# A change to a kernel

A Trainium2 kernel in raw Bass. Each change is traced through the code before it is run; then its result is given, and at the end why.

## The inputs

From the reference program:

~~~python
D_MODEL = 1024
BATCH = 1
SEQ = 1024
DEPTH = 1
DEC_BATCH = 8
DEC_SEQ = 4
PAST_LEN = 1024
PAGE_SIZE = 128
N_HEADS = 8
HEAD_DIM = 64
KV_HEADS = 4
ATT_WIDTH = N_HEADS * HEAD_DIM
IDX_HEADS = 8
IDX_DIM = 64
TOPK_MAX = 256
Q_BLOCK = 128
HG_HEADS = 4
HG_KDIM = 128
HG_VDIM = 128
HG_KWIDTH = HG_HEADS * HG_KDIM
HG_VWIDTH = HG_HEADS * HG_VDIM
HG_CHUNK = 64
D_FF = 2816
ROPE_THETA = 10000.0
NORM_EPS = 1e-6
_SEGMENTS = (ATT_WIDTH, KV_HEADS * HEAD_DIM, KV_HEADS * HEAD_DIM,
             IDX_HEADS * IDX_DIM, IDX_DIM, IDX_HEADS,
             HG_KWIDTH, HG_KWIDTH, HG_VWIDTH, HG_VWIDTH,
             D_MODEL, D_MODEL)
IN_COLS = sum(_SEGMENTS)
kernel_name = 'hybrid_dsa_hgrn2_macaron_step'
F32 = jnp.float32
~~~

The reference program's inputs, by name, type and shape:

~~~text
x_prompt: float32 [1, 1024, 1024]
x_sample: float32 [8, 4, 1024]
cache_k: float32 [1, 80, 128, 4, 64]
cache_v: float32 [1, 80, 128, 4, 64]
cache_idx_k: float32 [1, 80, 128, 64]
state_hgrn: float32 [1, 8, 4, 128, 128]
page_table: int32 [8, 8]
hg_lower_bound: float32 [2, 512]
ffn1_norm: float32 [1, 1024]
ffn1_w_gate: float32 [1, 1024, 2816]
ffn1_w_up: float32 [1, 1024, 2816]
ffn1_w_down: float32 [1, 2816, 1024]
mix_norm: float32 [1, 1024]
w_in: float32 [1, 1024, 5704]
q_norm: float32 [1, 64]
k_norm: float32 [1, 64]
hg_norm: float32 [1, 128]
w_branch_attn: float32 [1, 512, 1024]
w_branch_hgrn: float32 [1, 512, 1024]
w_out: float32 [1, 1024, 1024]
ffn2_norm: float32 [1, 1024]
ffn2_w_gate: float32 [1, 1024, 2816]
ffn2_w_up: float32 [1, 1024, 2816]
ffn2_w_down: float32 [1, 2816, 1024]
~~~

## The kernel

This version passes the check below. Parts that the changes do not touch are left out, as marked.

~~~python
import math
from contextlib import ExitStack
import numpy as np
import concourse.bass as bass
from concourse import mybir
from concourse.bass import DynSlice
F32 = mybir.dt.float32
F32R = mybir.dt.float32r
I32 = mybir.dt.int32
ACT = mybir.ActivationFunctionType
ALU = mybir.AluOpType
AX = mybir.AxisListType
P = 128
D = 1024
KD = D // P
SEQ = 1024
TILES = SEQ // P
TT = TILES + 1
DB, DT = 8, 4
NS = DB * DT
T = SEQ + NS
CH = 352
NCH = T // CH
TP = 1152
CHW = 384
CHUNK = [(0, 384), (384, 384), (768, 288)]
# ... lines 27 to 29 left out
EPS = 1e-6
UNIT = 1024
class Scope:
    retired = []
    def __init__(self, nc, tag):
        self.nc, self.tag, self.stack, self.sems, self.cleared = nc, tag, ExitStack(), [], []
        self.blocks = ExitStack()
# ... lines 37 to 41 left out
        for sem in self.cleared:
# ... lines 43 to 46 left out
    def sb(self, name, shape, dt=F32, side=None, align=32):
        return self.stack.enter_context(self.nc.sbuf_tensor(f"{self.tag}_{name}", shape, dt, side=side, align_bytes=align))
    def ps(self, name, shape, dt=F32):
        return self.stack.enter_context(self.nc.psum_tensor(f"{self.tag}_{name}", shape, dt))
    def sem(self, name):
        self.sems.append(self.nc.alloc_semaphore(name=f"{self.tag}_{name}"))
        return self.sems[-1]
# ... lines 54 to 56 left out
        for sem in Scope.retired:
            pool.sem_clear(sem)
        self.cleared = list(Scope.retired)
def split_product(nc, out, w_hi, w_lo, x_hi, x_lo, first, last):
    nc.tensor.matmul(out, w_hi, x_hi, start=first, stop=False)
    nc.tensor.matmul(out, w_hi, x_lo, start=False, stop=False)
    return nc.tensor.matmul(out, w_lo, x_hi, start=False, stop=last)
def idle_products(nc, out, ident, count):
    for _ in range(count):
        nc.tensor.matmul(out, ident[:, :], ident[:, :], start=True, stop=True)
RAW = 3
# ... lines 68 to 107 stand in the diff
        if x_in is not None:
            row_loaded = [s.sem(f"row_loaded{n}") for n in range(3)]
# ... lines 110 to 115 left out
        if y_out is not None:
            row_stored = [s.sem(f"row_stored{n}") for n in range(2)]
# ... lines 118 to 125 stand in the diff
        def size(c):
            return CHUNK[c][1]
        def width(n):
            return P if n < TILES else NS
        def tokens(n):
# ... lines 131 to 136 stand in the diff
            return OUTS_PER * LAST + KD * (c + 1)
        @block.sync
        def _(sp):
            def load(i, u, wait=True):
# ... lines 141 to 147 stand in the diff
                    dst = raw[:, u % RAW, :]
                sp.dma_start(dst, src).then_inc(raw_loaded[u % RAW], 16)
            if x_in is not None:
                xp = x_in[0][0].rearrange("(n p) d -> n p d", p=P)
                xs = x_in[1].rearrange("b t d -> (b t) d")
# ... lines 153 to 169 left out
                if next_gain is not None:
                    sp.dma_start(g[:, :], next_gain).then_inc(gain_in, 16)
# ... lines 172 to 181 stand in the diff
                    load(i, u)
            if x_out is not None:
                for c in range(NCH):
                    sp.wait_ge(down_added, added_through(c))
                    sp.dma_start(x_out[:, :, cols(c)], xT[:, :, cols(c)]).then_inc(x_stored, 16)
# ... lines 187 to 197 left out
        def _(pool):
            s.clear_retired(pool)
            def lo(i, u):
                pool.wait_ge(w_hi_done, 6 * i + u + 1)
                nc.gpsimd.tensor_tensor(wlo[:, u, :], raw[:, u % RAW, :], whi[:, u, :], ALU.subtract).then_inc(w_lo_done, 1)
# ... lines 203 to 214 left out
            if next_gain is not None:
                pool.wait_ge(w_lo_done, 6 * PAIRS)
                for e in range(NCH):
                    acc = total_sq[:, 0:size(e)]
# ... lines 219 to 228 left out
        def _(act):
# ... lines 230 to 241 left out
            def keep_x_low(n):
                act.wait_ge(x_turned, 2 * n + 1)
                nc.scalar.activation(xT[:, 0:HALF, tokens(n)], dn[:, 0, :].rearrange("p (a b) -> p a b", b=P)[:, :, 0:width(n)],
                                     ACT.Copy).then_inc(x_low_kept, 1)
            def keep_y_hi(n):
                for h in range(2):
                    act.wait_ge(y_turned, 2 * n + h + 1)
                    nc.scalar.activation(hhi[:, h * HALF:(h + 1) * HALF, tokens(n)], dn[:, 2 + h, :].rearrange(
                        "p (a b) -> p a b", b=P)[:, :, 0:width(n)], ACT.Copy).then_inc(y_hi_kept, 1)
# ... lines 251 to 274 stand in the diff
                if e >= NCH:
                    act.wait_ge(gu_done, QS * LAST + 2 * c + 2)
                for h in which:
                    act.wait_ge(scaled, 2 * (e - E0) + h + 1)
                    k = slice(h * HALF, (h + 1) * HALF)
                    nc.scalar.activation(hhi[:, k, cols(c)], full[:, k, 0:size(c)], ACT.Copy).then_inc(h_hi_done, 1)
            def hi(i, u):
                if u < 4:
                    if not isinstance(i, int) or i:
# ... lines 284 to 297 stand in the diff
                    row_inverse_root(n)
                    if n:
# ... lines 300 to 311 left out
                for q in range(2):
# ... lines 313 to 319 left out
                        keep_y_hi(n)
                    if q == 1:
# ... lines 322 to 337 stand in the diff
                h_hi(2)
                silu(0, 1)
# ... lines 340 to 384 left out
        def _(dve):
# ... lines 386 to 390 left out
            def newton(r, v, t):
                done(nc.vector.tensor_tensor(t, r, r, ALU.mult))
                done(nc.vector.tensor_tensor(t, t, v, ALU.mult))
                done(nc.vector.tensor_scalar(t, t, -0.5, 1.5, ALU.mult, ALU.add))
                done(nc.vector.tensor_tensor(r, r, t, ALU.mult))
# ... lines 396 to 415 left out
            def keep_y_lo(n):
                for h in range(2):
                    k = slice(h * HALF, (h + 1) * HALF)
                    dve.wait_ge(y_hi_kept, 2 * n + h + 1)
                    nc.vector.tensor_tensor(hlo[:, k, tokens(n)], dn[:, 2 + h, :].rearrange("p (a b) -> p a b", b=P)[
                        :, :, 0:width(n)], hhi[:, k, tokens(n)], ALU.subtract).then_inc(y_lo_kept, 1)
            def lo(u):
                dve.wait_ge(w_hi_done, u + 1)
# ... lines 424 to 450 stand in the diff
                c = e % NCH
                k = slice(h * HALF, (h + 1) * HALF)
                dve.wait_ge(h_hi_done, 2 * (e - E0) + h + 1)
                nc.vector.tensor_tensor(hlo[:, k, cols(c)], full[:, k, 0:size(c)], hhi[:, k, cols(c)], ALU.subtract
# ... lines 455 to 480 left out
            if x_in is not None:
# ... lines 482 to 496 left out
                for q in range(2):
                    product(0, q)
                    for n in range(5 + 2 * q, 7 + 2 * q):
                        row_in(n)
# ... lines 501 to 520 stand in the diff
            for q in range(2, QS):
# ... lines 522 to 580 left out
        def _(pe):
# ... lines 582 to 613 left out
            def sums(e):
                w = size(e % NCH)
                if e >= NCH:
                    pe.wait_ge(gathered, (KD - 1) * (e - E0 + 1))
                    if e > E0:
# ... lines 619 to 631 stand in the diff
                    pe.wait_ge(w_lo_done, 6 * i + 2 * b + 2)
# ... lines 633 to 672 left out
            if x_in is not None:
# ... lines 674 to 679 left out
                turn_y(2)
# ... lines 681 to 689 stand in the diff
                gate_up(0, q)
            for j in range(OUTS_PER):
                down(0, j)
            with pe.Fori(1, LAST) as i:
# ... lines 694 to 727 left out
CW = 256
SROW = P - NS
CHUNKS = [("ki", 1536, 0), ("q", 0, 0), ("v", 768, 0), ("q", 256, 2), ("hv", 2632, 0), ("k", 512, 0), ("hv", 2888, CW),
# ... lines 731 to 736 left out
WS = 4
# ... lines 738 to 743 left out
def token_projections(nc, hhi, hlo, w_in, q_gain, k_gain, cos, sin, ident, qT_d, kT_d, qiT_d, kiT_d, wi_d, hv_d,
# ... lines 745 to 748 left out
    with Scope(nc, "tok") as s:
        raw = s.sb("raw", [P, 2, KD, CW])
        whi = s.sb("whi", [P, WS, KD, CW], F32R)
        wlo = s.sb("wlo", [P, WS, KD, CW], F32R)
        taken = s.sb("taken", [P, 4, CW])
        sq = s.sb("sq", [P, 2, CW])
        var = s.sb("var", [P, 4])
        inv = s.sb("inv", [P, 4])
        root = s.sb("root", [P, 4])
        tmp = s.sb("tmp", [P, 4])
# ... lines 759 to 768 left out
        w_loaded = [s.sem(f"w_loaded{n}") for n in range(2)]
        tables_in, table_in = s.sem("tables_in"), s.sem("table_in")
        w_hi_done, w_lo_done = s.sem("w_hi_done"), s.sem("w_lo_done")
        proj_done, take_done, sq_done = s.sem("proj_done"), s.sem("take_done"), s.sem("sq_done")
        inv_done, root_done = s.sem("inv_done"), s.sem("root_done")
        step, out_done = s.sem("step"), s.sem("out_done")
# ... lines 775 to 797 left out
            def load(c):
                if c >= 2:
                    sp.wait_ge(w_lo_done, c - 1)
                w, at = width(c), CHUNKS[c][1]
                sp.dma_start(raw[:, c % 2, :, 0:w], wv[:, :, at:at + w]).then_inc(w_loaded[c % 2], 16)
# ... lines 803 to 891 left out
            def hi(c):
                w = width(c)
                act.wait_ge(w_loaded[c % 2], 16 * (c // 2) + 16)
                if c >= WS:
                    act.wait_ge(proj_done, STEPS.index((c - WS, TT - 1)) + 1)
                nc.scalar.activation(whi[:, c % WS, :, 0:w], raw[:, c % 2, :, 0:w], ACT.Copy).then_inc(w_hi_done, 1)
# ... lines 898 to 995 left out
SLABS = TILES - 2 + 1
# ... lines 997 to 1223 left out
SECTIONS = [("silu", 1608, 2, 0), ("silu", 3144, 2, 4), ("forget", 2120, 2, 8), ("gate", 3656, 8, 16)]
# ... lines 1225 to 1227 left out
        raw = s.sb("raw", [P, 2, UNIT], align=512)
        whi = s.sb("whi", [P, 2, UNIT], F32R)
        wlo = s.sb("wlo", [P, 2, UNIT], F32R)
# ... lines 1231 to 1238 left out
        gain = s.sb("gain", [P, SLABS], I32)
# ... lines 1240 to 1243 left out
        w_loaded = [s.sem(f"w_loaded{n}") for n in range(2)]
        w_hi_done, w_lo_done = s.sem("w_hi_done"), s.sem("w_lo_done")
# ... lines 1246 to 1253 left out
        def sections(engine, body, peel_last=False):
# ... lines 1255 to 1283 left out
            def body(n, i, pair, first):
                for u in range(2):
                    pool.wait_ge(w_hi_done, 2 * pair + u + 1)
                    nc.gpsimd.tensor_tensor(wlo[:, u, :], raw[:, u, :], whi[:, u, :], ALU.subtract).then_inc(w_lo_done, 1)
# ... lines 1288 to 1290 left out
            def body(n, i, pair, first):
                for u in range(2):
                    pe.wait_ge(w_lo_done, 2 * pair + u + 1)
                    for c in range(NCH):
                        cols, w_c = slice(CHUNK[c][0], CHUNK[c][0] + CHUNK[c][1]), CHUNK[c][1]
                        if not first:
                            pe.wait_ge(proj_read, 6 * pair + 3 * u + c - 5)
                        for k in range(KD):
                            w = slice(k * P, (k + 1) * P)
                            last = split_product(nc, proj[:, u, c, 0:w_c], whi[:, u, w], wlo[:, u, w], hhi[:, k, cols],
                                                 hlo[:, k, cols], k == 0, k == KD - 1)
                        last.then_inc(proj_done, 1)
# ... lines 1303 to 1305 left out
            def hi(u, pair):
                act.wait_ge(w_loaded[u], 16 * pair + 16)
                nc.scalar.activation(whi[:, u, :], raw[:, u, :], ACT.Copy).then_inc(w_hi_done, 1)
# ... lines 1309 to 1382 left out
def attention(nc, mixed_d, masks, pages, first_pages_in, table, qT_d, kT_d, v_prompt, v_sample, cache_k, cache_v, causal, own,
# ... lines 1384 to 1387 left out
    with Scope(nc, "att") as s:
# ... lines 1389 to 1419 left out
        loaded = {n: s.sem(f"{n}_in") for n in names}
# ... lines 1421 to 1431 left out
        mixed, share_done, heads_done, out_turned, out_kept = (s.sem("mixed"), s.sem("share_done"), s.sem("heads_done"),
                                                               s.sem("out_turned"), s.sem("out_kept"))
# ... lines 1434 to 1443 left out
        SCALE = HD ** -0.5
        out_ps = big[:, 4 * 512:5 * 512]
# ... lines 1446 to 1810 left out
UW = SEQ // 2 + NS
def recurrence(nc, mixed_d, feat_d, hv_d, state_in, state_prompt, state_sample, bound, hg_gain, resets, level_masks,
               ident, ones, xT, x_d, x_in, w_raw, load_first):
    RING = 4
    HALF_AT = (0, 4 * HD)
    with Scope(nc, "hg") as s:
# ... lines 1817 to 1834 left out
        S = s.sb("S", [P, 2, P])
# ... lines 1836 to 1839 left out
        sq = s.sb("sq", [P, UW])
        var = s.sb("var", [P, UW])
        root = s.sb("root", [P, UW])
# ... lines 1843 to 1851 left out
        gain = s.sb("gain", [P, 2])
        pairs = s.ps("pairs", [P, RING, 512])
# ... lines 1854 to 1857 left out
        tmp = sq
# ... lines 1859 to 1862 left out
        st_loaded, bound_in, reset_in, masks_in, gain_in, own_in = (s.sem("st_loaded"), s.sem("bound_in"), s.sem("reset_in"),
                                                                     s.sem("masks_in"), s.sem("gain_in"), s.sem("own_in"))
# ... lines 1865 to 1877 left out
        squared, summed, var_ready, logged, rooted, multiplied, factor_ready, root_ready, normed, rec_ready = (
            s.sem("squared"), s.sem("summed"), s.sem("var_ready"), s.sem("logged"), s.sem("rooted"), s.sem("multiplied"),
            s.sem("factor_ready"), s.sem("root_ready"), s.sem("normed"), s.sem("rec_ready"))
# ... lines 1881 to 1933 left out
        ENDS = ((slice(SEQ // 2, SEQ), slice(0, SEQ // 2)), (slice(SEQ, T), slice(SEQ // 2, WIDTH[1])))
# ... lines 1935 to 2021 left out
            def newton(h, u):
                V, w = 2 * h + u, WIDTH[u]
                pool.wait_ge(rooted, V + 1)
                nc.gpsimd.tensor_tensor(tmp[:, 0:w], root[:, 0:w], root[:, 0:w], ALU.mult).then_inc(multiplied, 1)
                pool.wait_ge(multiplied, 2 * V + 1)
                nc.gpsimd.tensor_tensor(tmp[:, 0:w], tmp[:, 0:w], var[:, 0:w], ALU.mult).then_inc(multiplied, 1)
            def refine(h, u):
                V, w = 2 * h + u, WIDTH[u]
                pool.wait_ge(factor_ready, V + 1)
                nc.gpsimd.tensor_tensor(root[:, 0:w], root[:, 0:w], tmp[:, 0:w], ALU.mult).then_inc(root_ready, 1)
# ... lines 2032 to 2104 left out
            def square(h, u):
                V, w = 2 * h + u, WIDTH[u]
                act.wait_ge(o_kept, chunks_through(h, u))
                wait(act, root_ready, V)
                nc.scalar.activation(sq[:, 0:w], oT[:, COLS[u]], ACT.Square, scale=float(P) ** -0.5).then_inc(squared, 1)
# ... lines 2110 to 2114 left out
            def inverse_root(h, u):
                V, w = 2 * h + u, WIDTH[u]
                act.wait_ge(var_ready, V + 1)
                wait(act, normed, V)
                nc.scalar.activation(root[:, 0:w], var[:, 0:w], ACT.Ln).then_inc(logged, 1)
                act.wait_ge(logged, V + 1)
                nc.scalar.activation(root[:, 0:w], root[:, 0:w], ACT.Exp, scale=-0.5).then_inc(rooted, 1)
# ... lines 2122 to 2299 left out
            def variance(h, u):
                V, w = 2 * h + u, WIDTH[u]
                dve.wait_ge(summed, V + 1)
                wait(dve, multiplied, 2 * V)
                if u == 0:
                    v, total = var[:, 0:w], sum_ps[:, 0, 0:w]
                else:
                    v, total = var[:, 0:w].rearrange("p (c t) -> p c t", c=2), sum_ps[:, :, 0:w // 2]
                nc.vector.tensor_scalar(v, total, 1.0 / P, EPS, ALU.mult, ALU.add).then_inc(var_ready, 1)
# ... lines 2309 to 2498 left out
def load_branch_weights(engine, w_attn, w_hgrn, raw, w_loaded, n, u):
    wa = w_attn.rearrange("(G g r d) n -> g d G r n", G=2, g=2, r=2)
    wr = w_hgrn.rearrange("(k p) n -> p k n", p=P)
    halves = raw[:, u, :].rearrange("p (m k f) -> p m k f", m=2, k=4)
    for g in range(2):
        for G in range(2):
# ... lines 2505 to 2522 stand in the diff
        gates_in = [s.sem(f"gates_in{n}") for n in range(2)]
        b_hi_done, b_lo_done = s.sem("b_hi_done"), s.sem("b_lo_done")
        w_hi_done, w_lo_done = s.sem("w_hi_done"), s.sem("w_lo_done")
        mult_done = s.sem("mult_done")
# ... lines 2527 to 2532 stand in the diff
            return x[:, 2 * j:2 * j + 2, c * CH:(c + 1) * CH]
        wo = w_out.rearrange("(k p) n -> p k n", p=P)
        def pairs(engine, body):
            body(0, 0, 0, True)
            with engine.Fori(1, 4) as i:
                body(0, i, i, False)
            with engine.Fori(0, 4) as i:
                body(1, i, i + 4, False)
        @block.sync
        def _(sp):
            def load_part(n):
                c, j = parts[n]
                if n >= RING:
                    sp.wait_ge(b_lo_done, n - RING + 1)
                sp.dma_start(branch[:, n % RING, :, :], part_of(mixed_d.rearrange("b p t -> p b t"), c, j)
                             ).then_inc(branch_in[n % RING], 16)
            def load_gates(i, y, first=False):
                u, c = y // 3, y % 3
# ... lines 2551 to 2557 stand in the diff
            for n in range(8):
# ... lines 2559 to 2564 left out
                load_gates(0, y)
# ... lines 2566 to 2571 stand in the diff
            def body(kind, i, pair, first):
                for u in range(2):
                    if first:
                        continue
                    pool.wait_ge(w_lo_done, 2 * pair + u - 1)
# ... lines 2577 to 2589 stand in the diff
                if n in (0, 5):
                    act.wait_ge(w_loaded[n // 5], 80)
                    hi(n // 5)
            with act.Fori(1, 4) as i:
                for u in range(2):
                    act.wait_ge(w_loaded[u], 80 * i + 80)
                    act.wait_ge(ps_done, 6 * i + 3 * u - 3)
                    hi(u)
            for u in range(2):
# ... lines 2599 to 2609 stand in the diff
                dve.wait_ge(w_hi_done, 2 * pair + u + 1)
                nc.vector.tensor_tensor(wlo[:, u, :], raw[:, u, :], whi[:, u, :], ALU.subtract).then_inc(w_lo_done, 1)
            def gate(i, u, c, first):
                y = 3 * u + c
                e = 6 * i + y
# ... lines 2615 to 2624 stand in the diff
                lo_ = mlo[:, DynSlice(2 * i + u, 1), c * CH:(c + 1) * CH].rearrange("p a t -> p (a t)")
                nc.vector.tensor_copy(hi, both[:, y % 2, :]).then_inc(m_hi_done, 1)
                dve.wait_ge(m_hi_done, e + 1)
                nc.vector.tensor_tensor(lo_, both[:, y % 2, :], hi, ALU.subtract).then_inc(m_lo_done, 1)
            def add(i, u, c):
                y = 3 * u + c
# ... lines 2631 to 2636 stand in the diff
            for n, (c, j) in enumerate(parts):
                dve.wait_ge(b_hi_done, n + 1)
                nc.vector.tensor_tensor(part_of(blo, c, j), branch[:, n % RING, :, :], part_of(bhi, c, j), ALU.subtract
# ... lines 2640 to 2655 left out
            lo(0, 4)
# ... lines 2657 to 2670 stand in the diff
                for u in range(2):
                    pe.wait_ge(w_lo_done, 2 * pair + u + 1)
                    for c in range(NCH):
                        y = 3 * u + c
                        cols = slice(c * CH, (c + 1) * CH)
# ... lines 2676 to 2686 left out
                        else:
# ... lines 2688 to 2691 left out
                            for k in range(KD):
                                w = slice(k * P, (k + 1) * P)
                                last = split_product(nc, out_ps[:, y % 3, 0:CH], whi[:, u, w], wlo[:, u, w],
                                                     mhi[:, k, cols], mlo[:, k, cols], k == 0, k == KD - 1)
                            last.then_inc(out_done, 1)
            idle_products(nc, out_ps[:, 3, 0:P], ident, 14)
            body(0, 0, 0, True)
# ... lines 2699 to 2706 stand in the diff
def build(nc, a, o):
    scratch = {name: nc.dram_tensor(f"scratch_{name}", shape, F32).ap()
               for name, shape in (("qT", (4, P, T)), ("kT", (2, P, T)), ("qiT", (4, P, T)), ("kiT", (1, P, T)),
                                   ("wi", (T, HEADS)), ("hv", (T, HG * P)), ("feat", (FEATS, P, T)), ("mixed", (8, P, T)),
                                   ("x", (P, KD, T)))}
    rows = {n: o[n].rearrange("a b t h d -> (a b t) (h d)") for n in ("k_prompt", "v_prompt", "k_sample", "v_sample")}
# ... lines 2713 to 2715 left out
    with Scope(nc, "core") as s:
        ident = s.sb("ident", [P, P])
        ones = s.sb("ones", [P, P])
        table = s.sb("table", [1, DB * PAGES], I32)
        w_loaded, x_in = [s.sem(f"w_loaded{u}") for u in range(2)], s.sem("x_in")
        values_in = [s.sem(f"values_in{n}") for n in range(SLOTS)]
        idx_pages_in, first_pages_in = s.sem("idx_pages_in"), s.sem("first_pages_in")
        with Scope(nc, "front") as front:
            hhi = front.sb("hhi", [P, KD, TP], F32R, side="right", align=512)
            hlo = front.sb("hlo", [P, KD, TP], F32R, side="right", align=512)
            with Scope(nc, "x1") as x1:
                xT = x1.sb("xT", [P, KD, T], align=512)
                feed_forward(nc, "ff1", xT, hhi, hlo, None, a["ffn1_w_gate"], a["ffn1_w_up"], a["ffn1_w_down"], ident, ones,
                             x_in=(a["x_prompt"], a["x_sample"]), gain_row=a["ffn1_norm"][0], next_gain=a["mix_norm"],
                             constants=a["t_ident"], x_out=scratch["x"])
# ... lines 2731 to 2749 left out
        with Scope(nc, "rear") as rear:
            xT = rear.sb("xT", [P, KD, T], align=512)
            with Scope(nc, "join") as join:
                w_raw = join.sb("w_raw", [P, 2, UNIT], side="right")
                w_attn, w_hgrn = a["w_branch_attn"][0], a["w_branch_hgrn"][0]
                def load_first(engine):
                    for u in range(2):
                        load_branch_weights(engine, w_attn, w_hgrn, w_raw, w_loaded, u, u)
                recurrence(nc, scratch["mixed"], scratch["feat"], scratch["hv"],
                           a["state_hgrn"][0].rearrange("b h k v -> h k b v"),
# ... lines 2760 to 2770 stand in the diff
            for sem in Scope.retired:
                pool.sem_clear(sem)
GAINS = ('mix_norm', 'ffn2_norm')
# ... lines 2774 to 2820 left out
~~~

## The check

Each version is built for the chip and then run in the instruction-level simulator with its race detector on. The run must end, and the outputs must be finite and agree with the reference within bounds. A version can fail by a data race, a semaphore race, a deadlock, NaN or inf, wrong values, a read of memory that it has not written, or a refusal by the build. The simulator fills memory that was never written with NaN and refuses most reads of bytes that still belong to an earlier tile.

## Change 1, to the kernel above

~~~diff
--- before.py
+++ after.py
@@ -68,40 +68,64 @@
 QS = 2 * NCH
 OUTS_PER = NCH * KD
 LOGS = "natural_log_exp_and_others"
+class EndRoom:
+    def __init__(self, scope):
+        self.square_sums = scope.sb("square_sums", [P, T])
+        self.root = self.square_sums[:, 0:CHW]
+        self.branches = scope.sb("branches", [P, 16 * T], F32R, align=512)
+        self.gain = scope.sb("end_gain", [P, KD])
+        weights = self.branches[:, 0:12 * UNIT].rearrange("p (a b) -> p a b", b=UNIT)
+        self.whi, self.wlo = weights[:, 0:6, :], weights[:, 6:12, :]
+        a = self.branches[:, 12 * UNIT:12 * UNIT + 4 * TP].rearrange("p (a b) -> p a b", b=TP)
+        self.ahi, self.alo = a[:, 0:2, :], a[:, 2:4, :]
+        self.loaded, self.gain_in = scope.sem("end_loaded"), scope.sem("end_gain_in")
+        self.w_hi_done, self.w_lo_done = scope.sem("end_hi_done"), scope.sem("end_lo_done")
+def gate_or_up(w_gate, w_up, n, u):
+    return (w_gate, w_up)[u % 2][0].rearrange("(k p) f -> p k f", p=P)[:, :, DynSlice((2 * n + u // 2) * P, P)]
 def feed_forward(nc, tag, xT, hhi, hlo, gain, w_gate, w_up, w_down, ident, ones, x_in=None, gain_row=None, next_gain=None,
-                 y_out=None, constants=None, x_out=None):
+                 y_out=None, constants=None, x_out=None, given=None):
     HALF = KD // 2
     LAST = PAIRS - 1
     E0 = NCH if x_in is not None else 0
+    S0 = NCH if x_in is not None else 1
     with Scope(nc, tag) as s:
         raw = s.sb("raw", [P, RAW, UNIT])
-        whi = s.sb("whi", [P, 6, UNIT], F32R)
-        wlo = s.sb("wlo", [P, 6, UNIT], F32R)
-        ahi = s.sb("ahi", [P, 2, TP], F32R)
-        alo = s.sb("alo", [P, 2, TP], F32R)
+        if given:
+            whi, wlo, ahi, alo, g = given.whi, given.wlo, given.ahi, given.alo, given.gain
+        else:
+            whi = s.sb("whi", [P, 6, UNIT], F32R)
+            wlo = s.sb("wlo", [P, 6, UNIT], F32R)
+            ahi = s.sb("ahi", [P, 2, TP], F32R)
+            alo = s.sb("alo", [P, 2, TP], F32R)
+            g = s.sb("gain", [P, KD])
         act_out = s.sb("silu", [P, 2, CHW])
         prod = s.sb("prod", [P, CHW])
-        room = s.sb("room", [P, 12 * CHW])
-        g = s.sb("gain", [P, KD])
+        room = s.sb("room", [P, (KD + 1 if given else 12) * CHW])
         small = s.sb("small", [P, 4, TT])
         gu = s.ps("gu", [P, 2, 2, 512])
         dn = s.ps("dn", [P, 4, 512])
-        rows = [room[:, n * D:(n + 1) * D] for n in range(3)]
-        gain_rows = room[:, 3 * D:4 * D]
-        junk = room[:, 4 * D:4 * D + D // 2].bitcast(mybir.dt.bfloat16)
-        sq = room[:, 0:2 * CHW].rearrange("p (a b) -> p a b", a=2)
-        full = room[:, 2 * CHW:10 * CHW].rearrange("p (a b) -> p a b", a=KD)
-        var = room[:, 10 * CHW:11 * CHW]
-        root = room[:, 11 * CHW:12 * CHW]
+        if x_in is not None:
+            rows = [room[:, n * D:(n + 1) * D] for n in range(3)]
+            gain_rows = room[:, 3 * D:4 * D]
+            junk = room[:, 4 * D:4 * D + D // 2].bitcast(mybir.dt.bfloat16)
+            sq = room[:, 0:2 * CHW].rearrange("p (a b) -> p a b", a=2)
+            full = room[:, 2 * CHW:10 * CHW].rearrange("p (a b) -> p a b", a=KD)
+            root = room[:, 11 * CHW:12 * CHW]
+        else:
+            full = room[:, 0:KD * CHW].rearrange("p (a b) -> p a b", a=KD)
+            root = room[:, KD * CHW:(KD + 1) * CHW]
         rows_out = [room[:, n * D:(n + 1) * D] for n in range(2)]
         total_sq = raw[:, 0, 0:CHW]
         sumsq, row_var, row_root, row_tmp = (small[:, n, :] for n in range(4))
-        gain_in = s.sem("gain_in")
+        gain_in = given.gain_in if given else s.sem("gain_in")
         squared, summed, var_ready, gathered = s.sem("squared"), s.sem("summed"), s.sem("var_ready"), s.sem("gathered")
         logged, rooted, step, scaled = s.sem("logged"), s.sem("rooted"), s.sem("step"), s.sem("scaled")
         h_hi_done, h_lo_done = s.sem("h_hi_done"), s.sem("h_lo_done")
         raw_loaded = [s.sem(f"raw_loaded{n}") for n in range(RAW)]
-        w_hi_done, w_lo_done = s.sem("w_hi_done"), s.sem("w_lo_done")
+        if given:
+            w_hi_done, w_lo_done = given.w_hi_done, given.w_lo_done
+        else:
+            w_hi_done, w_lo_done = s.sem("w_hi_done"), s.sem("w_lo_done")
         gu_done, silu_done, prod_done = s.sem("gu_done"), s.sem("silu_done"), s.sem("prod_done")
         a_hi_done, a_lo_done = s.sem("a_hi_done"), s.sem("a_lo_done")
         down_done, down_added = s.sem("down_done"), s.sem("down_added")
@@ -118,8 +142,6 @@
             low_turned, high_turned = s.sem("low_turned"), s.sem("high_turned")
             low_kept, high_kept = s.sem("low_kept"), s.sem("high_kept")
         block = s.block()
-        wg = w_gate[0].rearrange("(k p) f -> p k f", p=P)
-        wu = w_up[0].rearrange("(k p) f -> p k f", p=P)
         wd = w_down[0].rearrange("(j p) n -> j p n", p=P)
         def cols(c):
             return slice(CHUNK[c][0], CHUNK[c][0] + CHUNK[c][1])
@@ -131,6 +153,8 @@
             return slice(n * P, n * P + width(n))
         def tiles_within(c):
             return (CHUNK[c][0] + CHUNK[c][1]) // P if c < NCH - 1 else TT
+        def var(e):
+            return given.square_sums[:, cols(e)] if e < NCH else room[:, 10 * CHW:10 * CHW + size(e % NCH)]
         def bank(i, j):
             return j % 3 if next_gain is not None and isinstance(i, int) and i == LAST else j % 4
         def added_through(c):
@@ -141,7 +165,7 @@
                 if wait:
                     sp.wait_ge(w_lo_done, 6 * i + u - RAW + 1)
                 if u < 4:
-                    src = (wg, wu)[u % 2][:, :, DynSlice((2 * i + u // 2) * P, P)]
+                    src = gate_or_up(w_gate, w_up, i, u)
                     dst = raw[:, u % RAW, :].rearrange("p (k f) -> p k f", k=KD)
                 else:
                     src = wd[DynSlice(2 * i + u - 4, 1)].rearrange("a p n -> (a p) n")
@@ -172,10 +196,7 @@
                 load(0, 4)
                 load(0, 5)
             else:
-                sp.dma_start(g[:, :], gain).then_inc(gain_in, 16)
-                for u in range(RAW):
-                    load(0, u, False)
-                for u in range(RAW, 6):
+                for u in range(4, 6):
                     load(0, u)
             with sp.Fori(1, PAIRS) as i:
                 for u in range(6):
@@ -251,24 +272,19 @@
             def square(e, which=range(KD)):
                 c = e % NCH
                 for k in which:
-                    if e >= NCH:
-                        act.wait_ge(down_added, added_through(c) - KD + k + 1)
-                    if e < NCH:
-                        if KD * e + k >= 2:
-                            act.wait_ge(summed, KD * e + k - 1)
-                    else:
-                        if k >= 2:
-                            act.wait_ge(gathered, (KD - 1) * (e - E0) + max(k - 2, 1))
-                        elif e > E0:
-                            act.wait_ge(gathered, (KD - 1) * (e - E0))
+                    act.wait_ge(down_added, added_through(c) - KD + k + 1)
+                    if k >= 2:
+                        act.wait_ge(gathered, (KD - 1) * (e - E0) + max(k - 2, 1))
+                    elif e > E0:
+                        act.wait_ge(gathered, (KD - 1) * (e - E0))
                     nc.scalar.activation(sq[:, k % 2, 0:size(c)], xT[:, k, cols(c)], ACT.Square).then_inc(squared, 1)
             def inverse_root(e):
                 w = size(e % NCH)
-                act.wait_ge(var_ready, e - E0 + 1)
-                if e > E0:
+                act.wait_ge(var_ready, e - S0 + 1)
+                if e > S0:
                     act.wait_ge(scaled, 2 * (e - E0))
-                nc.scalar.activation(root[:, 0:w], var[:, 0:w], ACT.Ln).then_inc(logged, 1)
-                act.wait_ge(logged, e - E0 + 1)
+                nc.scalar.activation(root[:, 0:w], var(e), ACT.Ln).then_inc(logged, 1)
+                act.wait_ge(logged, e - S0 + 1)
                 nc.scalar.activation(root[:, 0:w], root[:, 0:w], ACT.Exp, scale=-0.5).then_inc(rooted, 1)
             def h_hi(e, which=(0, 1)):
                 c = e % NCH
@@ -284,14 +300,14 @@
                         act.wait_ge(gu_done, QS * i)
                 elif not isinstance(i, int) or i:
                     act.wait_ge(down_done, OUTS_PER * i)
-                act.wait_ge(raw_loaded[u % RAW], 32 * i + 16 * (u // RAW) + 16)
+                act.wait_ge(raw_loaded[u % RAW], 32 * i + 16 * (u // RAW) + 16 - (16 * (2 if u % RAW == 0 else 1) if given else 0))
                 nc.scalar.activation(whi[:, u, :], raw[:, u % RAW, :], ACT.Copy).then_inc(w_hi_done, 1)
             def silu(i, q):
                 act.wait_ge(gu_done, QS * i + q + 1)
                 w = size(q // 2)
                 nc.scalar.activation(act_out[:, q % 2, 0:w], gu[:, q % 2, 0, 0:w], ACT.Silu).then_inc(silu_done, 1)
-            nc.scalar.preload_act_table_set(LOGS)
             if x_in is not None:
+                nc.scalar.preload_act_table_set(LOGS)
                 for n in range(3):
                     row_square(n)
                     keep_x_low(n)
@@ -322,16 +338,9 @@
                         hi(0, 4)
                         hi(0, 5)
             else:
-                square(0)
-                inverse_root(0)
-                hi(0, 0)
-                square(1)
-                hi(0, 1)
                 h_hi(0)
-                hi(0, 2)
-                hi(0, 3)
+                nc.scalar.preload_act_table_set(LOGS)
                 inverse_root(1)
-                square(2)
                 h_hi(1)
                 inverse_root(2)
                 silu(0, 0)
@@ -424,27 +433,27 @@
                 nc.vector.tensor_tensor(wlo[:, u, :], raw[:, u % RAW, :], whi[:, u, :], ALU.subtract).then_inc(w_lo_done, 1)
             def total(e):
                 w = size(e % NCH)
-                return dn[:, 2 + e % 2, 0:w] if e < NCH else dn[:, 3, 0:w]
+                return dn[:, 1 + e, 0:w] if e < NCH else dn[:, 3, 0:w]
             def variance(e):
-                dve.wait_ge(summed, KD * (e - E0 + 1) if e < NCH else e - E0 + 1)
-                if e > E0:
-                    dve.wait_ge(rooted, e - E0)
-                nc.vector.tensor_scalar(var[:, 0:size(e % NCH)], total(e), 1.0 / D, EPS, ALU.mult, ALU.add
+                dve.wait_ge(summed, e - S0 + 1)
+                if e > max(S0, NCH):
+                    dve.wait_ge(rooted, e - S0)
+                nc.vector.tensor_scalar(var(e), total(e), 1.0 / D, EPS, ALU.mult, ALU.add
                                         ).then_inc(var_ready, 1)
             def refine(e):
                 w = size(e % NCH)
-                dve.wait_ge(rooted, e - E0 + 1)
+                dve.wait_ge(rooted, e - S0 + 1)
                 if e == NCH - 1:
                     dve.wait_ge(a_lo_done, 1)
                 elif e >= NCH:
                     dve.wait_ge(a_lo_done, QS * LAST + (5 if e == NCH else QS))
-                newton(root[:, 0:w], var[:, 0:w], prod[:, 0:w])
+                newton(root[:, 0:w], var(e), prod[:, 0:w])
             def scale(e, k):
                 c = e % NCH
                 if e > E0 and k % HALF == 0:
                     dve.wait_ge(h_lo_done, 2 * (e - E0) + k // HALF - 1)
                 m = nc.vector.scalar_tensor_tensor(full[:, k, 0:size(c)], xT[:, k, cols(c)], g[:, k:k + 1],
-                                                   root[:, 0:size(c)], ALU.mult, ALU.mult)
+                                                   given.root if e < S0 and given else root[:, 0:size(c)], ALU.mult, ALU.mult)
                 if k % HALF == HALF - 1:
                     m.then_inc(scaled, 1)
             def h_lo(e, h):
@@ -501,20 +510,14 @@
                     for n in range(5 + 2 * q, 7 + 2 * q):
                         keep_y_lo(n)
             else:
-                variance(0)
-                lo(0)
                 dve.wait_ge(gain_in, 16)
-                refine(0)
                 for k in range(KD):
                     scale(0, k)
-                lo(1)
                 h_lo(0, 0)
                 h_lo(0, 1)
-                variance(1)
-                lo(2)
-                lo(3)
+                for e in range(S0, NCH):
+                    variance(e)
                 normalise(1)
-                variance(2)
                 product(0, 0)
                 normalise(2)
                 product(0, 1)
@@ -619,13 +622,8 @@
                         pe.wait_ge(var_ready, e - E0)
                     nc.tensor.matmul(dn[:, 3, 0:w], ones[:, :], total_sq[:, 0:w], start=True, stop=True).then_inc(summed, 1)
                     return
-                out = dn[:, 2 + e % 2, 0:w]
-                if e % NCH >= 2:
-                    pe.wait_ge(var_ready, e - E0 - 1)
-                for k in range(KD):
-                    pe.wait_ge(squared, KD * (e - E0) + k + 1)
-                    nc.tensor.matmul(out, ones[:, :], sq[:, k % 2, 0:w], start=(k == 0), stop=(k == KD - 1)
-                                     ).then_inc(summed, 1)
+                nc.tensor.matmul(dn[:, 1 + e, 0:w], ones[:, :], given.square_sums[:, cols(e)], start=True, stop=True
+                                 ).then_inc(summed, 1)
             def gate_up(i, q, between=None):
                 c, b = q // 2, q % 2
                 if c == 0:
@@ -681,9 +679,9 @@
                 for q in range(3):
                     gate_up(0, q, rows_between)
             else:
-                idle_products(nc, gu[:, 1, 1, 0:P], ident, 10)
-                for e in range(NCH):
+                for e in range(S0, NCH):
                     sums(e)
+                idle_products(nc, gu[:, 1, 1, 0:P], ident, 16)
                 for q in range(3):
                     gate_up(0, q)
             for q in range(3, QS):
@@ -2505,18 +2503,26 @@
             engine.dma_start(halves[g * HD:(g + 1) * HD, 0, 2 * G:2 * G + 2, :], wa[g][:, G, :, DynSlice(n * P, P)]
                              ).then_inc(w_loaded[u], 16)
     engine.dma_start(halves[:, 1, :, :], wr[:, :, DynSlice(n * P, P)]).then_inc(w_loaded[u], 16)
-def merge(nc, xT, x_in, mixed_d, feat_d, w_attn, w_hgrn, w_out, raw, w_loaded, ident):
+def merge(nc, xT, x_in, mixed_d, feat_d, w_attn, w_hgrn, w_out, raw, w_loaded, ident, ones, end, w_gate, w_up, end_gain):
     RING = 3
     with Scope(nc, "merge") as s:
-        bhi = s.sb("bhi", [P, 8, T], F32R)
-        blo = s.sb("blo", [P, 8, T], F32R)
+        bhi = end.branches[:, 0:8 * T].rearrange("p (a b) -> p a b", b=T)
+        blo = end.branches[:, 8 * T:16 * T].rearrange("p (a b) -> p a b", b=T)
+        square_sums = end.square_sums
         mhi = s.sb("mhi", [P, KD, T], F32R)
         mlo = s.sb("mlo", [P, KD, T], F32R)
         whi = s.sb("whi", [P, 2, UNIT], F32R)
         wlo = s.sb("wlo", [P, 2, UNIT], F32R)
         branch = s.sb("branch", [P, RING, 2, CH])
-        gates = s.sb("gates", [P, 2, 2, CH])
-        both = s.sb("both", [P, 2, CH])
+        gates_room = s.sb("gates", [P, 3, CH])
+        both = square_sums[:, 0:2 * CH].rearrange("p (a b) -> p a b", a=2)
+        gates = [[gates_room[:, 0, :], gates_room[:, 1, :]], [gates_room[:, 2, :], square_sums[:, 2 * CH:3 * CH]]]
+        SQUARES = 2 * RING
+        squares = branch[:, :, :, :].rearrange("p a b c -> p (a b) c")
+        end_raw = gates_room[:, :, :].rearrange("p a b -> p (a b)")[:, 0:UNIT]
+        var = square_sums[:, 0:CHW]
+        free = branch[:, :, :, :].rearrange("p a b c -> p (a b c)")
+        root, tmp = free[:, 0:CHW], free[:, 2 * CH:2 * CH + CHW]
         ps = s.ps("ps", [P, 2, 2, 512])
         out_ps = s.ps("out_ps", [P, 4, 512])
         branch_in = [s.sem(f"branch_in{n}") for n in range(RING)]
@@ -2527,6 +2533,9 @@
         ps_done, gated, summed, m_hi_done, m_lo_done = (s.sem("ps_done"), s.sem("gated"), s.sem("summed"),
                                                         s.sem("m_hi_done"), s.sem("m_lo_done"))
         out_done, out_added = s.sem("out_done"), s.sem("out_added")
+        squared, gathered, last_gathered = s.sem("squared"), s.sem("gathered"), s.sem("last_gathered")
+        var_summed, var_ready, logged, rooted, refined = (s.sem("var_summed"), s.sem("var_ready"), s.sem("logged"),
+                                                          s.sem("rooted"), s.sem("refined"))
         block = s.block()
         parts = [(c, j) for c in range(NCH) for j in range(4)]
         def part_of(x, c, j):
@@ -2551,7 +2560,7 @@
                 if not first:
                     sp.wait_ge(gated, 12 * i + 2 * y - 2)
                 for m in range(2):
-                    sp.dma_start(gates[:, y % 2, m, :],
+                    sp.dma_start(gates[y % 2][m],
                                  feat_d[DynSlice(16 + 8 * m + 2 * i + u, 1)][:, :, c * CH:(c + 1) * CH
                                                                              ].rearrange("a p t -> (a p) t")
                                  ).then_inc(gates_in[y % 2], 16)
@@ -2566,6 +2575,13 @@
             with sp.Fori(1, 4) as i:
                 for y in range(6):
                     load_gates(i, y)
+            sp.wait_ge(ps_done, 24)
+            sp.wait_ge(gated, 48)
+            sp.dma_start(end.gain[:, :], end_gain).then_inc(end.gain_in, 16)
+            for u in range(4):
+                if u:
+                    sp.wait_ge(end.w_lo_done, u)
+                sp.dma_start(end_raw.rearrange("p (k f) -> p k f", k=KD), gate_or_up(w_gate, w_up, 0, u)).then_inc(end.loaded, 16)
         @block.gpsimd
         def _(pool):
             s.clear_retired(pool)
@@ -2577,13 +2593,45 @@
                     if kind == 0:
                         load_branch_weights(pool, w_attn, w_hgrn, raw, w_loaded, 2 * i + u, u)
                     else:
-                        pool.dma_start(raw[:, u, :].rearrange("p (k f) -> p k f", k=KD), wo[:, :, DynSlice((2 * i + u) * P, P)]
+                        pool.dma_start(raw[:, u, :].rearrange("p (k f) -> p k f", k=KD), wo[:, :, (2 * i + u) * P:(2 * i + u + 1) * P]
                                        ).then_inc(w_loaded[u], 16)
-            pairs(pool, body)
+                        if 2 * i + u >= 5:
+                            gather(2 * i + u - 4)
+            def gather(m):
+                for c in range(NCH):
+                    n = NCH * (m - 1) + c
+                    acc = square_sums[:, c * CH:(c + 1) * CH]
+                    pool.wait_ge(squared, n + NCH + 1)
+                    if n >= NCH:
+                        pool.wait_ge(gathered, n - NCH + 1)
+                    nc.gpsimd.tensor_tensor(acc, acc, squares[:, n % SQUARES, :], ALU.add).then_inc(gathered, 1)
+            body(0, 0, 0, True)
+            with pool.Fori(1, 4) as i:
+                body(0, i, i, False)
+            for i in range(4):
+                body(1, i, i + 4, False)
+            gather(4)
+            gather(5)
         @block.scalar
         def _(act):
             def hi(u):
                 nc.scalar.activation(whi[:, u, :], raw[:, u, :], ACT.Copy).then_inc(w_hi_done, 1)
+            def square(m):
+                for c in range(NCH):
+                    n = NCH * (m - 1) + c
+                    act.wait_ge(out_added, n + NCH + 1)
+                    if n >= SQUARES:
+                        act.wait_ge(gathered, n - SQUARES + 1)
+                    dst = squares[:, n % SQUARES, :] if m else square_sums[:, c * CH:(c + 1) * CH]
+                    nc.scalar.activation(dst, xT[:, m, c * CH:(c + 1) * CH], ACT.Square).then_inc(squared, 1)
+            def last_square(n):
+                act.wait_ge(out_added, 18 + n + 1)
+                act.wait_ge(gathered, 15)
+                nc.scalar.activation(squares[:, n, :], xT[:, KD - 2 + n % 2, n // 2 * CH:(n // 2 + 1) * CH], ACT.Square
+                                     ).then_inc(squared, 1)
+            def end_hi(u):
+                act.wait_ge(end.loaded, 16 * u + 16)
+                nc.scalar.activation(end.whi[:, u, :], end_raw, ACT.Copy).then_inc(end.w_hi_done, 1)
             for n, (c, j) in enumerate(parts):
                 act.wait_ge(branch_in[n % RING], 16 * (n // RING) + 16)
                 nc.scalar.activation(part_of(bhi, c, j), branch[:, n % RING, :, :], ACT.Copy).then_inc(b_hi_done, 1)
@@ -2599,11 +2647,22 @@
                 act.wait_ge(w_loaded[u], 16 + 320)
                 act.wait_ge(ps_done, 24 - 3 * (1 - u))
                 hi(u)
-            with act.Fori(1, 4) as i:
+            for i in range(1, 4):
                 for u in range(2):
                     act.wait_ge(w_loaded[u], 16 * i + 16 + 320)
                     act.wait_ge(out_done, 6 * i + 3 * u - 3)
                     hi(u)
+                    square(2 * i + u - 2)
+                    if 2 <= 2 * i + u - 1 < 6:
+                        end_hi(2 * i + u - 3)
+            for n in range(5):
+                last_square(n)
+            act.wait_ge(var_ready, 1)
+            act.wait_ge(last_gathered, 4)
+            nc.scalar.activation(root, var, ACT.Ln).then_inc(logged, 1)
+            act.wait_ge(logged, 1)
+            nc.scalar.activation(root, root, ACT.Exp, scale=-0.5).then_inc(rooted, 1)
+            last_square(5)
         @block.vector
         def _(dve):
             def lo(u, pair):
@@ -2615,10 +2674,10 @@
                 dve.wait_ge(ps_done, e + 1)
                 dve.wait_ge(gates_in[y % 2], 32 * (3 * i + y // 2) + 32)
                 for m in range(2):
-                    g = gates[:, y % 2, m, :]
+                    g = gates[y % 2][m]
                     nc.vector.tensor_tensor(g, g, ps[:, y % 2, m, 0:CH], ALU.mult).then_inc(mult_done, 1)
                 dve.wait_ge(mult_done, 2 * e + 2)
-                nc.vector.tensor_tensor(both[:, y % 2, :], gates[:, y % 2, 0, :], gates[:, y % 2, 1, :], ALU.add
+                nc.vector.tensor_tensor(both[:, y % 2, :], gates[y % 2][0], gates[y % 2][1], ALU.add
                                         ).then_inc(gated, 2)
                 dve.wait_ge(gated, 2 * e + 2)
                 hi = mhi[:, DynSlice(2 * i + u, 1), c * CH:(c + 1) * CH].rearrange("p a t -> p (a t)")
@@ -2631,6 +2690,21 @@
                 dve.wait_ge(out_done, 6 * i + y + 1)
                 x = xT[:, DynSlice(2 * i + u, 1), c * CH:(c + 1) * CH].rearrange("p a t -> p (a t)")
                 nc.vector.tensor_tensor(x, x, out_ps[:, y % 3, 0:CH], ALU.add).then_inc(out_added, 1)
+            def last_add(n):
+                dve.wait_ge(out_done, 18 + n + 1)
+                x = xT[:, KD - 2 + n % 2, n // 2 * CH:(n // 2 + 1) * CH]
+                nc.vector.tensor_tensor(x, x, out_ps[:, n % 3, 0:CH], ALU.add).then_inc(out_added, 1)
+            def last_gather(n):
+                acc = square_sums[:, n // 2 * CH:(n // 2 + 1) * CH]
+                dve.wait_ge(gathered, 15)
+                dve.wait_ge(squared, 18 + n + 1)
+                if n % 2:
+                    dve.wait_ge(last_gathered, n)
+                nc.vector.tensor_tensor(acc, acc, squares[:, n, :], ALU.add).then_inc(last_gathered, 1)
+            def end_lo(u):
+                dve.wait_ge(end.w_hi_done, u + 1)
+                nc.vector.tensor_tensor(end.wlo[:, u, :], end_raw, end.whi[:, u, :], ALU.subtract
+                                        ).then_inc(end.w_lo_done, 1)
             def gates_of(i, u, first=False):
                 for c in range(NCH):
                     gate(i, u, c, first)
@@ -2657,14 +2731,35 @@
             gates_of(3, 1)
             lo(1, 4)
             dve.wait_ge(x_in, 16)
-            with dve.Fori(0, 3) as i:
+            for i in range(3):
                 for u in range(2):
                     for c in range(NCH):
                         add(i, u, c)
                     lo(u, i + 5)
-            for u in range(2):
-                for c in range(NCH):
-                    add(3, u, c)
+                    if i:
+                        end_lo(2 * i + u - 2)
+            last_add(0)
+            last_add(1)
+            last_gather(0)
+            last_add(2)
+            last_gather(1)
+            last_add(3)
+            last_gather(2)
+            last_gather(3)
+            last_add(4)
+            dve.wait_ge(var_summed, 1)
+            nc.vector.tensor_scalar(var, ps[:, 0, 0, 0:CHW], 1.0 / D, EPS, ALU.mult, ALU.add).then_inc(var_ready, 1)
+            last_gather(4)
+            dve.wait_ge(rooted, 1)
+            nc.vector.tensor_tensor(tmp, root, root, ALU.mult).then_inc(refined, 1)
+            dve.wait_ge(refined, 1)
+            nc.vector.tensor_tensor(tmp, tmp, var, ALU.mult).then_inc(refined, 1)
+            dve.wait_ge(refined, 2)
+            nc.vector.tensor_scalar(tmp, tmp, -0.5, 1.5, ALU.mult, ALU.add).then_inc(refined, 1)
+            dve.wait_ge(refined, 3)
+            nc.vector.tensor_tensor(end.root, root, tmp, ALU.mult).then_inc(refined, 1)
+            last_add(5)
+            last_gather(5)
         @block.tensor
         def _(pe):
             def body(kind, i, pair, first):
@@ -2699,8 +2794,21 @@
             with pe.Fori(1, 4) as i:
                 body(0, i, i, False)
             body(1, 0, 4, True)
-            with pe.Fori(1, 4) as i:
+            with pe.Fori(1, 3) as i:
                 body(1, i, i + 4, False)
+            for n in range(6):
+                c, u = n // 2, n % 2
+                if n == 5:
+                    pe.wait_ge(last_gathered, 4)
+                    nc.tensor.matmul(ps[:, 0, 0, 0:CHW], ones[:, :], square_sums[:, 0:CHW], start=True, stop=True
+                                     ).then_inc(var_summed, 1)
+                pe.wait_ge(w_lo_done, 14 + u + 1)
+                pe.wait_ge(out_added, 18 + n - 2)
+                for k in range(KD):
+                    w = slice(k * P, (k + 1) * P)
+                    last = split_product(nc, out_ps[:, n % 3, 0:CH], whi[:, u, w], wlo[:, u, w],
+                                         mhi[:, k, c * CH:(c + 1) * CH], mlo[:, k, c * CH:(c + 1) * CH], k == 0, k == KD - 1)
+                last.then_inc(out_done, 1)
 OUTS = [("y_prompt", (1, SEQ, D)), ("y_sample", (DB, DT, D)), ("k_prompt", (1, 1, SEQ, KV, HD)), ("v_prompt", (1, 1, SEQ, KV, HD)),
         ("idx_k_prompt", (1, 1, SEQ, HD)), ("hgrn_prompt", (1, 1, HG, P, P)), ("k_sample", (1, DB, DT, KV, HD)),
         ("v_sample", (1, DB, DT, KV, HD)), ("idx_k_sample", (1, DB, DT, HD)), ("hgrn_sample", (1, DB, HG, P, P))]
@@ -2760,11 +2868,13 @@
                            o["hgrn_prompt"].rearrange("a b h k v -> (a b h) k v"),
                            o["hgrn_sample"].rearrange("a b h k v -> h k (a b) v"), a["hg_lower_bound"], a["hg_norm"],
                            a["t_resets"], a["t_levels"], ident, ones, xT, scratch["x"], x_in, w_raw, load_first)
-                merge(nc, xT, x_in, scratch["mixed"], scratch["feat"], w_attn, w_hgrn, a["w_out"][0], w_raw, w_loaded, ident)
+                end = EndRoom(rear)
+                merge(nc, xT, x_in, scratch["mixed"], scratch["feat"], w_attn, w_hgrn, a["w_out"][0], w_raw, w_loaded, ident, ones,
+                      end, a["ffn2_w_gate"], a["ffn2_w_up"], a["ffn2_norm"])
             hhi = rear.sb("hhi", [P, KD, TP], F32R, side="right", align=512)
             hlo = rear.sb("hlo", [P, KD, TP], F32R, side="right", align=512)
             feed_forward(nc, "ff2", xT, hhi, hlo, a["ffn2_norm"], a["ffn2_w_gate"], a["ffn2_w_up"], a["ffn2_w_down"], ident,
-                         ones, y_out=(o["y_prompt"], o["y_sample"]))
+                         ones, y_out=(o["y_prompt"], o["y_sample"]), given=end)
     with nc.Block() as block:
         @block.gpsimd
         def _(pool):
~~~

### Trace

1. Hunks in order.
- `EndRoom`: square_sums, an F32R `branches` room that later holds whi/wlo/ahi/alo, the gain, 4 semaphores. `gate_or_up` replaces wg/wu.
- feed_forward head: `given`, `S0`; room shrinks to 9 x CHW; var moves into square_sums.
- SP: ff2 loads only u=4,5 first. ACT: square, inverse_root, offset in `hi`. DVE: variance, refine, scale. PE: `sums` in dn banks 2,3.
- merge: bhi/blo in branches; both and one gate in square_sums; squares, root, tmp in branch; end_raw in gates.
- merge engines: SP end loads; Pool gather; ACT square, last_square, end_hi; DVE last_add, last_gather, end_lo, a Newton step; PE last six products and the variance product.
- build: EndRoom allocated before merge.

2. Space in merge, bytes per partition. ident, ones and table take 512+512+256=1280, so xT (align 512) starts at 1536 and ends at 35328. square_sums ends at 39552. branches aligns to 39936 and ends at 107520; gain ends at 107552. mhi and mlo end at 175136, whi/wlo at 191520, branch at 199968, gates (3x352x4=4224) at 204192. w_raw on the right adds 8192: 212384. The Trainium skill's SBUF page leaves about 208 KiB usable, so a few hundred bytes remain. The version before reaches 211968 by the same sum.

3. Space in ff2: 107552 + raw 12288 + silu 3072 + prod 1536 + room 13824 + small 160 = 138432; hhi and hlo add 73728: 212160. It fits. In `branches`, 12x1024 + 4x1152 = 16896 = 16x1056 exactly.

4. Does `square(0)` overwrite live `both` or a gate? Before it ACT waits `out_done, 6*i+3*u-3` = 3 and then `out_added` 1,2,3. The adds stand on the DVE queue behind every gate. PE's own mlo waits are left out. The out_added increments come from DVE instructions behind the last `lo_` read, with `lo(1, 4)` and x_in waits between. VectorE is strict FIFO, and the product that reads all k of mlo for c=2 has completed at out_done 3. That closes it.

5. Square ring, 6 slots. square(1) is n=0..2, square(5) is n=12..14. Slot n needs `gathered >= n-5`: n=6 needs 1, n=14 needs 9. Gather n waits `squared >= n+4` (n=0: 4, after the three of square(0); n=14: 18), and the accumulator waits `gathered >= n-2`. Rows 0 to 5 are covered, gathered ends at 15.

6. Can Pool and ACT block each other? Pool issues block 5's load, then gather(1), needing squared 6 from ACT i=1,u=1. It issues block 6, then gather(2), needing 9 from i=2,u=0, whose hi uses block 4. It issues block 7, then gather(3), needing 12 from i=2,u=1, whose hi uses block 5. ACT's square(4) needs gathered 6 and square(5) needs 9; each is available. No cycle.

7. End weights. SP waits ps_done 24 and gated 48, so bhi/blo and the gates are finished before end_raw and end.whi are written. Load u waits `end.w_lo_done >= u`; one DMA at a time is in flight on end.loaded. ACT calls end_hi(0..3) at 2i+u=3..6. DVE calls end_lo(0..3) after lo for pairs 6,6,7,7. end_hi(1) needs end_lo(0), which follows lo(0,6), needing w_hi_done 13; ACT's hi for that comes before end_hi(1). The last: end_hi(3) needs end_lo(2), behind lo(0,7) at w_hi_done 15, issued earlier in the same ACT trip. This closes without a cycle.

8. Last six products. PE's Fori(1,3) ends at out_done 18. Product n waits w_lo_done 15 or 16, and `out_added >= 16+n`: bank n%3 was last used by index 15+n, whose add brings 16+n. The change of order to c-major matches last_add: `KD-2+n%2`, `n//2`.

9. Run of the tail: adds 0,1; last_square(0) sees out_added 19 and gathered 15; gather 0 sees squared 19. Adds 2,3 and gathers 1,2,3 follow, last_gathered 4. PE finishes n=4 with only out_added 20, then takes the variance product. DVE's last_add(4) needs out_done 23, which precedes that product. Then var_summed, var_ready, last_gather(4) with squared 23 from the five squares. ACT's Ln/Exp follow, then last_square(5) needs out_added 24; DVE reaches last_add(5) after rooted. No cycle.

10. Does the 384-wide product read unfinished columns? It covers chunk 0 and columns 352 to 383 of chunk 1; last_gathered 4 includes both rows of both. gathers 4 and 5 touch 704 and up. var overwrites 0:384 after var_summed. `root` covers slots 0 and part of 1, `tmp` slots 2 and part of 3; ACT waits `last_gathered, 4` first, and DVE writes tmp after rooted. Slots 4 and 5 lie outside. The Newton steps each wait refined 1,2,3, so end.root over var is safe.

11. ff2 counts. Skipped loads u=0..3 remove two from slot 0 and one from slots 1 and 2. u=4,i=0: 32-16=16, the first load there. u=0,i=1: 48-32=16; u=3,i=1: 64-32=32; u=1,i=1: 48-16=32. Correct. load(0,4) waits w_lo_done 2, already 4; load(1,0) waits 4, slot 0 is unused; load(1,1) waits 5, after the low part of u=4.

12. Normalisation in ff2. sums(1),(2) give summed 1,2 in dn banks 2,3; variance reads the same `1 + e`, and writes var in place after its own product ended. inverse_root waits var_ready 1,2, and the second also scaled 4, so root is no longer read. scale(0) uses given.root, 384 wide; gain_in 16 comes from merge's DMA. For ff1 S0=E0=3 gives the old numbers, and var(e>=3) is the old room slice. With refine(0) gone, the count inside `done` lies in left-out lines, as does the body of normalise.

13. Are the operands legal? Pool touches only SBUF; DVE takes one PSUM input; ones and square_sums are both F32; whi is written as F32R; 384 columns fit a bank. EndRoom's semaphores belong to rear, which outlives merge; the printed clearing covers only retired ones.

14. Weighing: no fault was found. The riskiest access is the variance product over square_sums[0:384] and the overwrite by var and end.root; `pe.wait_ge(last_gathered, 4)` and `dve.wait_ge(var_summed, 1)` close it. What remains open is the few hundred bytes of spare room and the left-out step counts. The forecast is a pass.

Verdict before the run: it passes the check (chance of passing: 80 in 100).

### Result

The version passed the check. It also gave the right result on a Trainium2 chip.

## Why change 1 passed

A near version failed with a data race:

~~~text
RaceCondition: Single-core race (core 0)
WRITE(merge_branch) without proper synchronization with prior op READ(merge_branch) which is Pool instruction #278, but this WRITE is only synchronized with Pool instructions through #277.
Prior Instruction I-18280 :  PL TensorTensor wait:S[merge_gathered]>=7 out=[dt.float32@rear_square_sums_set:[[1056, 128], [1, 352]]] in=[dt.float32@rear_square_sums_set:[[1056, 128], [1, 352]], dt.float32@merge_branch_set+1056:[[2112, 128], [1, 352]]] op=AluOpType.add  update:S[merge_gathered]++1
[cut]
~~~

From that version to this one:

~~~diff
--- before.py
+++ after.py
@@ -2656,6 +2656,4 @@
                     if 2 <= 2 * i + u - 1 < 6:
                         end_hi(2 * i + u - 3)
-            square(KD - 4)
-            square(KD - 3)
             for n in range(5):
                 last_square(n)
~~~

Six slots of `squares` lie in `branch`. ACT may rewrite a slot only after the gather that reads it. In the loop, `square(2 * i + u - 2)` already covers m=0 to 5, and `act.wait_ge(gathered, n - SQUARES + 1)` guards each reuse. The last of these, n=14, waits for 9. The next write of slots 3 to 5 is `last_square`, behind `act.wait_ge(gathered, 15)`.

The near version repeated `square(KD - 4)` and `square(KD - 3)` after the loop. The message names a Pool add with wait `S[merge_gathered]>=7`. That is n=9, since n-3+1=7, and its input at +1056 is 3x352, slot 3. The repeated n=9 write into slot 3 asks only for gathered 4, while the gather that reads the slot brings 10. ACT's strongest earlier wait was 9, the gather of n=8, which fits "only synchronized with Pool instructions through #277", one short of #278. The ACT write is not named, but the repeated n=9 is the likely one.

By the code, the repeats would also add 6 to `squared`, making 24 before any last square, so `dve.wait_ge(squared, 18 + n + 1)` would no longer prove its square (not run). The deciding rule comes from code and message: a slot's reuse must be ordered after its latest reader, here by a wait that covers the count of that reader.

The trace in hindsight. The forecast was right. Step 5 decided it, with step 9: n=6 waits for 1, n=14 for 9, gathered ends at 15, and the last squares ask for 15. The space sums (212384 and 212160 against about 208 KiB) and the slot offsets of step 11 hold. The passing build settles the doubt about the few hundred spare bytes. Steps 4 and 12 leaned partly on left-out lines: PE's mlo waits, `done` and `normalise`. The pass in the simulator shows no fault there, and the chip run gave the right result. Step 5 stopped at n=14 and did not follow slots 3 to 5 to their next writer; step 9 supplies that wait only for `last_square(0)`, though the same line serves all.

To carry over. When ring writes move between a loop and a tail, list every write of each slot once, and check that each rewrite is ordered after the slot's latest reader. A repeated call reuses an old threshold that is already met, and also shifts the counts that later waits rely on.
